# A change to a kernel

A Trainium2 kernel in raw Bass. Each change is traced through the code before it is run; then its result is given, and at the end why.

## The inputs

From the reference program:

~~~python
D_MODEL = 1024
BATCH = 1
SEQ = 512
DEPTH = 1
MIX_WIDTH = D_MODEL
NSA_WIDTH = MIX_WIDTH // 2
NSA_HEAD_DIM = 64
NSA_HEADS = NSA_WIDTH // NSA_HEAD_DIM
NSA_KV_HEADS = 2
NSA_GROUP = NSA_HEADS // NSA_KV_HEADS
NSA_KV_WIDTH = NSA_KV_HEADS * NSA_HEAD_DIM
CMP_STRIDE = 16
CMP_BLOCK = 2 * CMP_STRIDE
CMP_HIDDEN = 4 * NSA_HEAD_DIM
SEL_BLOCK = 64
N_SELECT = 16
WINDOW = 512
Q_BLOCK = 128
FORCED_SCORE = 1.0e4
MLSTM_WIDTH = MIX_WIDTH - NSA_WIDTH
MLSTM_HEADS = 4
MLSTM_V_DIM = MLSTM_WIDTH // MLSTM_HEADS
MLSTM_QK_DIM = MLSTM_V_DIM // 2
MLSTM_QK_WIDTH = MLSTM_HEADS * MLSTM_QK_DIM
MLSTM_CHUNK = 64
CONV_WIDTH = 4
REL_BUCKETS = 32
REL_MAX_DISTANCE = 128
MEM_TOKENS = 256
XATTN_HEADS = 4
XATTN_HEAD_DIM = D_MODEL // XATTN_HEADS
D_FF = -(-8 * D_MODEL // (3 * 256)) * 256
NORM_EPS = 1e-6
NEG_INF = -1.0e30
IN_WIDTH = sum(IN_SIZES)
IN_OFFSETS = tuple(int(o) for o in np.cumsum(IN_SIZES)[:-1])
DEPTH_2 = 2
N_A = DEPTH_2 // 2
N_B = DEPTH_2 - N_A
N_HEADS = 16
def setup_inputs(seed=0):
    out = dict(first_inputs(seed))
    for name, value in second_inputs(seed + 1).items():
        if name != "x":
            out[name + "_2"] = value
    return out
def setup_inputs(seed=0):
    import zlib
    import numpy as np
    out = dict(_drawn_inputs(seed))
    spreads = {}
    factors = {'cmp_pos_k': 8.0,
     'cmp_pos_v': 6.615,
     'conv_b': 5.522,
     'mlstm_norm': 3.57,
     'mix_norm_post': 3.404,
     'xattn_norm_pre': 4.263,
     'mem_norm': 2.747,
     'xattn_norm_post': 4.194,
     'ffn_norm_pre': 3.757,
     'ffn_norm_post': 5.925,
     'ffn1_norm_2': 8.0,
     'mix_norm_2': 8.0,
     'ffn2_norm_2': 8.0,
     'conv_b_pw1_2': 59.51,
     'conv_b_dw_2': 53.205,
     'conv_ln_g_2': 45.592,
     'conv_ln_b_2': 64.0,
     'conv_b_pw2_2': 61.584,
     'kv_norm_2': 26.468,
     'final_norm_2': 8.698}
    for name, (base, spread) in spreads.items():
        noise = np.random.default_rng([zlib.crc32(name.encode()), seed]).standard_normal(out[name].shape)
        drawn = base * np.exp(spread * noise) if base else spread * noise
        out[name] = __import__('jax').numpy.asarray(drawn.astype(out[name].dtype))
    for name, factor in factors.items():
        out[name] = (out[name] * factor).astype(out[name].dtype)
    return out
~~~

## The kernel

This version passes the check below. Parts that the changes do not touch are left out, as marked.

~~~python
import concourse.bass as bass
import numpy as np
from concourse import mybir
from contextlib import ExitStack
P = 128
D, S, MEM, DFF = 1024, 512, 256, 2816
HALF = 256
KC = D // P
FC = DFF // P
TB = S // P
DH = 64
NCMP = S // 16 - 1
# ... lines 13 to 20 stand in the diff
STICKS = {0: (0, S), 1: (S, S - P), 3: (2 * S - P, P), 2: (2 * S, S - 2 * P)}
STICK = 2 * S + S // 2
UNIT = KC * P
RING = 4
DN_KS = [(0, 8), (8, 8), (16, 6)]
GT, MI, MF = 0, 32, 64
HBM_BIAS = P + S
STAGES = [("in", 24, 24), ("cmp", 8, 0), ("out", 8, 8), ("xkv", 16, 16), ("xq", 8, 8), ("xo", 8, 8),
          ("gu0", 44, 44), ("dn0", 24, 8), ("gu1", 44, 44), ("dn1", 24, 8), ("pw1", 16, 16),
          ("pw2", 8, 8), ("gu2", 44, 44), ("dn2", 24, 8), ("kv", 16, 16), ("gu3", 44, 44),
          ("dn3", 24, 8), ("q", 8, 8), ("o", 8, 8), ("gu4", 44, 44), ("dn4", 24, 8)]
OPERANDS = [("mix", 8), ("cmp", 2), ("nsa", 4), ("ml", 4), ("mem", 8), ("xq", 8), ("xo", 8),
            ("gu0", 16), ("gu1", 16), ("pw1", 8), ("pw2", 8), ("gu2", 8), ("kv", 8), ("gu3", 8),
# ... lines 34 to 40 stand in the diff
           ("xattn_norm_post", 8), ("ffn_norm_pre", 8), ("ffn_norm_post", 8), ("ffn1_0", 8),
           ("ffn1_1", 8), ("mix_0", 8), ("mix_1", 8), ("ffn2_0", 8), ("ffn2_1", 8), ("kv_norm", 8),
           ("final_norm", 8), ("b_pw1", 16), ("b_dw", 8), ("ln_g", 8), ("ln_b", 8), ("b_pw2", 8),
           ("w_dw", 8 * TAPS), ("conv_w", 16), ("conv_b", 4), ("mlstm_norm", 4), ("pos_k", 16),
           ("pos_v", 16)]
CONSTS = [("ident", P), ("ones", P), ("minus_ones", P), ("mask_from_query", P), ("minus_from_here", P), ("not_after", P),
          ("pick", 4 * P), ("to_row", 16), ("has_block", 1), ("one", 1), ("zero", 1), ("norm_eps", 1), ("ln_eps", 1)]
def starts(sizes):
    found, at = {}, 0
# ... lines 50 to 52 left out
U0, UNITS = starts(STAGES)
B0, _ = starts([(n, b) for n, _, b in STAGES])
UEND = {n: U0[n] + k for n, k, _ in STAGES}
BEND = {n: B0[n] + b for n, _, b in STAGES}
R0, _ = starts(OPERANDS)
SQ0, _ = starts([(n, sq) for n, sq, _, _ in NORMS])
ACTED0, _ = starts([("gu0", FC), ("gu1", FC), ("pw1", KC), ("gu2", FC), ("gu3", FC), ("gu4", FC)])
SUM0, _ = starts([(n, sums) for n, _, sums, _ in NORMS])
NORM, _ = starts([(n, stats) for n, _, _, stats in NORMS])
VEC, NVEC = starts(VECTORS)
CST, NCST = starts(CONSTS)
def rounds(eng, n, peel=0):
    for i in range(min(peel, n)):
        yield i
    if n > peel:
        with eng.Fori(peel, n) as i:
            yield i
class Steps:
    def __init__(self, eng, sem):
        self.eng, self.sem, self.base, self.n = eng, sem, 0, 0
    def done(self, instruction):
        self.eng.wait_ge(self.sem, self.mark(instruction))
# ... lines 75 to 78 left out
    def loop(self, n, per, peel=0):
        first = self.base + self.n
# ... lines 81 to 85 left out
def block_program(nc, t, out):
    f32, f32r = mybir.dt.float32, mybir.dt.float32r
    ALU, ACT, AX = mybir.AluOpType, mybir.ActivationFunctionType, mybir.AxisListType
    mult, add, sub, amax, amin = ALU.mult, ALU.add, ALU.subtract, ALU.max, ALU.min
    ctx = ExitStack()
    with ctx:
# ... lines 92 to 94 left out
        def sem(name):
            return ctx.enter_context(nc.semaphore(name))
        def dram(name, shape):
            return nc.dram_tensor(name, shape, f32).ap()
        w_raw, w_hi, w_lo = sb("w_raw", RING * UNIT), sb("w_hi", RING * UNIT, f32r), sb("w_lo", RING * UNIT, f32r)
        x = sb("x", KC * S)
        vec, cst = sb("vec", NVEC), sb("cst", NCST)
        rB = sb("rB", S)
        sq, acc = sb("sq", 2 * S), sb("acc", S)
        t0, t1 = sb("t0", S), sb("t1", S)
# ... lines 105 to 111 left out
        with ExitStack() as ph:
# ... lines 113 to 119 left out
            with ExitStack() as q:
                p2 = held(q)
# ... lines 122 to 132 left out
            with ExitStack() as q:
                p2 = held(q)
                rows = p2("rows", 5 * S)
                a_col, decay, weight = p2("a_col", TB * 4), p2("decay", 2 * S), p2("weight", 2 * S)
                diag, floor, h_ml = p2("diag", 2 * P), p2("floor", S), p2("h_ml", 4 * S)
        with ExitStack() as ph:
# ... lines 139 to 141 left out
            kx, vx, qx = p("kx", KC * MEM), p("vx", 2 * D), p("qx", KC * S)
            px, pxT = p("px", 3 * MEM), p("pxT", 2 * 2 * S)
        with ExitStack() as ph:
            p = held(ph)
            o_hi, o_lo = p("o_hi", KC * S, f32r), p("o_lo", KC * S, f32r)
            with ExitStack() as q:
# ... lines 148 to 154 stand in the diff
                s_l, s_w = p2("s_l", 2 * STICK), p2("s_w", 2 * STICK)
                s_later = p2("s_later", 2 * 3 * P)
                ident_b, mask_b = held(q)("ident_b", P, mybir.dt.bfloat16), held(q)("mask_b", P, mybir.dt.bfloat16)
        banks = [ctx.enter_context(nc.psum_tensor(f"bank{i}", [P, 4 * S], f32)) for i in range(2)]
        bank = [banks[i // 4][:, (i % 4) * S:(i % 4 + 1) * S] for i in range(8)]
        bias_dram, qkv_dram = dram("bias_by_distance", (8, HBM_BIAS)), dram("stick_qkv", (KC, P, 3, S))
        raw_in = [sem(f"raw_in{i}") for i in range(RING)]
        w_hi_made, w_lo_made = sem("w_hi_made"), sem("w_lo_made")
        w_used = sem("w_used")
        evacuated = sem("evacuated")
        op_hi, op_lo = sem("op_hi"), sem("op_lo")
        f_hi, f_lo = sem("f_hi"), sem("f_lo")
        squared, summed = sem("squared"), sem("summed")
        stat_done, root_done, r_done = sem("stat_done"), sem("root_done"), sem("r_done")
        vec_in, cst_in, mem_in = sem("vec_in"), sem("cst_in"), sem("mem_in")
        x_in = [sem(f"x_in{i}") for i in range(4)]
        posted = sem("posted")
        y_half, yb_late = sem("y_half"), sem("yb_late")
        x_squared, x_summed = sem("x_squared"), sem("x_summed")
        acted, inner_made, acted_mix, m_out = (sem(n) for n in ("acted", "inner_made", "acted_mix", "ml_out"))
        dve_step, act_step, pe_step = sem("dve_step"), sem("act_step"), sem("pe_step")
        spilled, fetched = ([sem(f"{n}{i}") for i in range(2)] for n in ("spilled", "fetched"))
        rel_in, bias_psum, bias_sb, bias_out, toep_in = (sem(n) for n in ("rel_in", "bias_psum", "bias_sb", "bias_out", "toep_in"))
        v_ready, v_turned, v_stored = sem("v_ready"), sem("v_turned"), sem("v_stored")
        conv_in, gates_in, gates_turned, gates_out = (sem(n) for n in ("conv_in", "gates_in", "gates_turned", "gates_out"))
        gathered, hid_done, hid_bias, hid_act, cmp_proj, cmp_out = (sem(n) for n in ("gathered", "hid_done", "hid_bias", "hid_act", "cmp_proj", "cmp_out"))
        n_q, n_qk, n_add, n_exp, n_scaled, n_turned, n_pT, n_pv = (sem("nsa_" + n) for n in ("q", "qk", "add", "exp", "scaled", "turned", "pT", "pv"))
        m_row, m_col, m_colout, m_bc, m_floor, m_qk, m_diag, m_decay, m_weight, m_pv, m_h, m_sq, m_sum, m_root = (
# ... lines 183 to 190 stand in the diff
        gb_in, bias_fill, pad_done, gather_part, gates_part, m_abs = (sem(n) for n in ("gb_in", "bias_fill", "pad_done", "gather_part", "gates_part", "ml_abs"))
        def cut(tile, k, w=S):
            return tile[:, bass.ds(k * w, w)]
        def col(name, c=0):
            return vec[:, bass.ds(c + VEC[name], 1)]
        def const(name, rows=P, lo=0, hi=None):
            size = dict(CONSTS)[name]
# ... lines 198 to 205 stand in the diff
            return slice(half * n, half * n + n)
        def pair_of(tile, p, half):
            return tile[:, 2 * p * S:(2 * p + 2) * S].rearrange("p (c n) -> p c n", n=S)[:, :, tokens(half)]
        def half_of(tile, c, half):
# ... lines 210 to 216 left out
        def _(sp):
# ... lines 218 to 230 left out
            def stage(name, w):
                w = flat(w)
                q0 = U0[name] // RING
                for it in rounds(sp, w.shape[0] // RING):
                    for j in range(RING):
                        load(j, w[bass.ds(RING * it + j, 1)].rearrange("u p n -> (u p) n"), q0 + it)
            def stage_down(name, w):
                w = flat(w)
                q0 = U0[name] // RING
                for it in rounds(sp, KC // 4):
                    for j in range(12):
                        k0, kn = DN_KS[j % 3]
# ... lines 243 to 288 left out
        def _(pe):
            def columns_by_half(dst, w, o, at, n, start, stop):
                for c in range(0, n, HALF):
                    last = nc.tensor.matmul(dst[:, c:c + HALF], w, o[:, at + c:at + c + HALF], start=start and c == 0,
                                            stop=stop, skip_group_check=True)
                return last
            def unit(q, j, dst, ks, hi, lo, start, stop, n=S, made=None, wait=op_lo):
                slot, q = j % RING, q + j // RING
                pe.wait_ge(w_lo_made, 4 * q + slot + 1)
                for i, k in enumerate(ks):
                    if made is not None:
                        pe.wait_ge(wait, made + k + 1)
                    at = slot * UNIT + i * P
                    parts = ((w_hi, hi), (w_lo, hi), (w_hi, lo))
                    for m, (w, o) in enumerate(parts):
                        last = columns_by_half(dst, w[:, at:at + P], o, k * n, n, start and i == 0 and m == 0,
                                               stop and i == len(ks) - 1 and m == 2)
                last.then_inc(w_used, 1)
            def bank_free(b):
                if not (isinstance(b, int) and b < 4):
                    pe.wait_ge(evacuated, b - 3)
            def feature_sum(name, n=S):
                pe.wait_ge(summed, SUM0[name] + 9)
                nc.tensor.matmul(bank[7][:, 0:n], const("ones"), acc[:, 0:n], start=True, stop=True).then_inc(stat_done, 1)
            def dense(name, hi, lo, operand, norm=None, n=S):
                for it in rounds(pe, stage_blocks[name] // 4, peel=1):
                    for j in range(4):
                        bank_free(B0[name] + 4 * it + j)
                        first = isinstance(it, int) and it == 0 and j == 0
                        unit(U0[name] // 4 + it, j, bank[j], range(KC), hi, lo, True, True, n,
                             made=R0[operand] if first else None)
                        if first and norm:
                            feature_sum(norm, n)
# ... lines 322 to 332 left out
                    last = nc.tensor.matmul(bank[b][:, 0:HALF], const("ones"), sq_x[:, half * S + i * HALF:half * S + (i + 1) * HALF],
                                            start=i == 0, stop=i == 1)
# ... lines 335 to 337 left out
                nc.tensor.matmul(bank[b][:, 0:HALF], const("ones"), acc[:, tokens(half)], start=True, stop=True).then_inc(stat_done, 1)
# ... lines 339 to 533 left out
                nc.tensor.matmul(bank[6 + hd % 2][:, kb * P:S], const("ones"), src, start=kb == 0,
                                 stop=kb == 3).then_inc(m_pv, 1)
# ... lines 536 to 584 left out
            for it in range(2):
                for j in range(4):
                    bank_free(B0["xkv"] + 4 * it + j)
                    unit(U0["xkv"] // 4 + it, j, bank[j], range(KC), m_hi, m_lo, True, True, MEM,
                         made=R0["mem"] if it == 0 and j == 0 else None)
# ... lines 590 to 607 left out
            for s in range(16 + 2):
# ... lines 609 to 617 left out
                if r >= 0:
# ... lines 619 to 626 left out
                    if qb == 3:
                        pe.wait_ge(x_pT, r + 1)
                        for dv in range(2):
                            c = 2 * hd + dv
                            if c >= 2:
                                pe.wait_ge(op_lo, R0["xo"] + c - 1)
                            for k in range(2):
                                last = nc.tensor.matmul(bank[4 + dv][:], vx[:, k * D + c * P:k * D + (c + 1) * P],
                                                        pxT[:, ((hd % 2) * 2 + k) * S:((hd % 2) * 2 + k + 1) * S],
                                                        start=k == 0, stop=k == 1)
                            last.then_inc(x_pv, 1)
            dense_then_halves("xo", h_hi, h_lo, "xo", "post_x")
            dense_after_post("gu0", h_hi, h_lo, "gu0", "post_x")
# ... lines 640 to 676 stand in the diff
            dense("gu3", h_hi, h_lo, "gu3")
            down("dn3", 3)
            dense("q", h_hi, h_lo, "q", "q")
            def stick_scores(it, jj):
# ... lines 681 to 688 left out
                for kb, (at, n) in STICKS.items():
                    nc.tensor.matmul(z[:, at:at + n], kT[rs, kb * P:(kb + 1) * P], qT_[rs, kb * P:S],
                                     start=kb != 3, stop=False, skip_group_check=True)
                    last = nc.tensor.matmul(z[:, at:at + P], mask_b[:], ident_b[:], start=False, stop=False,
                                            skip_group_check=True)
# ... lines 694 to 716 left out
            def stick_values(it, jj):
# ... lines 718 to 723 left out
                src, dst = s_w[:, half * STICK:(half + 1) * STICK], bank[3][half * DH:(half + 1) * DH, :]
# ... lines 725 to 735 left out
            for it in rounds(pe, KC // 2, peel=1):
                first = isinstance(it, int) and it == 0
# ... lines 738 to 751 left out
        def _(act):
            steps = Steps(act, act_step)
            def split(name, it, per, j):
                q, slot = U0[name] // RING + it * (per // RING) + j // RING, j % RING
                if isinstance(q, int) and 4 * q + slot >= UNITS:
                    return
                act.wait_ge(raw_in[slot], 16 * (q + 1))
                if not (isinstance(q, int) and q == 0):
                    act.wait_ge(w_used, 4 * q + slot - 3)
                nc.scalar.activation(cut(w_hi, slot, UNIT), cut(w_raw, slot, UNIT), ACT.Copy).then_inc(w_hi_made, 1)
            def chunk(norm, c, k, gain, src=x, hi=h_hi, n=S):
                if not (isinstance(c, int) and c == 0 and NORM[norm] == 0):
                    act.wait_ge(summed, SUM0[norm] + c)
                nc.scalar.activation(sq[:, (k % 2) * S:(k % 2) * S + n], cut(src, c, n), ACT.Square).then_inc(squared, 1)
                if gain is not None:
                    nc.scalar.activation(cut(hi, c, n), cut(src, c, n), ACT.Copy, scale=col(gain, c)).then_inc(op_hi, 1)
# ... lines 768 to 778 stand in the diff
                        if after:
                            after(it, j)
            def gate_up(name, f, norm, posted_first=False):
                def inner(it, j):
                    if j % 2:
                        c = 2 * it + j // 2
                        act.wait_ge(evacuated, B0[name] + 4 * it + j)
                        nc.scalar.activation(t0[:], t0[:], ACT.Silu).then_inc(acted, 1)
                        act.wait_ge(inner_made, FC * f + c + 1)
                        nc.scalar.activation(cut(a_hi, c), t1[:], ACT.Copy).then_inc(f_hi, 1)
                stage(name, norm, inner, posted_first=posted_first)
            def down(name, norm, gain, src=x):
                def result(it, j):
                    if j % 3 == 2:
                        c = 4 * it + j // 3
                        act.wait_ge(evacuated, B0[name] + c + 1)
                        chunk(norm, c, j // 3, gain, src)
                stage(name, None, result, per=12, peel=2 if name == "dn4" else 0)
            def post_tile(norm, src, dst, gain, c, half=None):
# ... lines 798 to 800 left out
                nc.scalar.activation(dst[:, c * S + at:c * S + at + n], src[:, 0:n], ACT.Copy,
                                     scale=col(gain, c)).then_inc(yb_late if half else evacuated, 1)
            def half_root(name, half, b):
                act.wait_ge(stat_done, NORM[name] + half + 1)
                nc.scalar.activation(rB[:, tokens(half)], bank[b][:, 0:HALF], ACT.Sqrt, scale=1.0 / D,
                                     bias=const("norm_eps")).then_inc(root_done, 1)
            def operand_pair(post, base, gain, half, p):
# ... lines 808 to 812 left out
                dst = cut(sq_x, half) if p == 0 else cut(sq, 1)
# ... lines 814 to 981 left out
                        post_tile("post_ffn", bank[c % 4], yb_h, "ffn_norm_post", c)
            act.wait_ge(y_half, 5)
            post_tile("post_ffn", bank[3], yb_h, "ffn_norm_post", 7, 0)
# ... lines 985 to 989 left out
            act.wait_ge(w_used, UEND["dn0"])
            post_tile("post_ffn", bank[4], yb_h, "ffn_norm_post", 7, 1)
            split("gu1", 0, 4, 3)
            operand_pair("post_ffn", 16, "ffn1_0", 0, 1)
            operand_pair("post_ffn", 16, "ffn1_0", 0, 2)
            half_root("post_ffn", 1, 4)
            operand_pair("post_ffn", 16, "ffn1_0", 0, 3)
# ... lines 997 to 1053 stand in the diff
                for it in rounds(act, 2, peel=1 if m == 1 else 0):
                    for j in range(4):
                        split("kv", it + m0 // 4, 4, j + 2)
                        if m == 1 and isinstance(it, int) and it == 0 and j == 0:
                            root("kv")
                        act.wait_ge(evacuated, B0["kv"] + m0 + 4 * it + j + 1)
                        act.dma_start(qkv_dram[bass.ds(4 * it + j, 1), :, m, :].rearrange("c p n -> (c p) n"),
                                      (t0, t1)[j % 2][:]).then_inc(spilled[j % 2], 16)
            act.wait_ge(w_used, UEND["kv"])
            for c in range(KC):
                nc.scalar.activation(cut(h_hi, c), cut(x, c), ACT.Copy, scale=col("ffn1_1", c)).then_inc(op_hi, 1)
# ... lines 1065 to 1083 left out
            for it in steps.loop(KC // 2, 4, peel=1):
                first = isinstance(it, int) and it == 0
# ... lines 1086 to 1111 left out
        def _(dve):
            steps = Steps(dve, dve_step)
            V = nc.vector
            def split(name, it, per, j):
                q, slot = U0[name] // RING + it * (per // RING) + j // RING, j % RING
                if isinstance(q, int) and 4 * q + slot >= UNITS:
                    return
                dve.wait_ge(w_hi_made, 4 * q + slot + 1)
                V.tensor_tensor(cut(w_lo, slot, UNIT), cut(w_raw, slot, UNIT), cut(w_hi, slot, UNIT).bitcast(f32), sub).then_inc(w_lo_made, 1)
            def lo_part(operand, c, gain, src=x, hi=h_hi, lo=h_lo, n=S):
                dve.wait_ge(op_hi, R0[operand] + c + 1)
                hi_c = cut(hi, c, n).bitcast(f32)
                if gain is None:
                    V.tensor_tensor(cut(lo, c, n), cut(src, c, n), hi_c, sub).then_inc(op_lo, 1)
                else:
                    V.scalar_tensor_tensor(cut(lo, c, n), cut(src, c, n), col(gain, c), hi_c, mult, sub).then_inc(op_lo, 1)
            def factor(name, dst=rB, n=S):
                dve.wait_ge(root_done, NORM[name] + 1)
                return V.reciprocal(dst[:, 0:n], dst[:, 0:n])
            def scaled(dst, src, r=None, by=None):
                r = rB[:] if r is None else r
# ... lines 1133 to 1139 stand in the diff
                    split(name, 0, per, 2)
# ... lines 1141 to 1147 stand in the diff
            def gate_up(name, f, norm, posted_first=False):
                def inner(it, j):
                    c = 2 * it + j // 2
                    b = B0[name] + 4 * it + j
                    src = bank[gu_bank(it, j) if posted_first else j]
                    if j % 2 and not (isinstance(c, int) and FC * f + c == 0):
                        dve.wait_ge(f_lo, FC * f + c)
                    scaled((t0, t1)[j % 2][:], src[:]).then_inc(evacuated, 1)
                    if j % 2:
                        dve.wait_ge(acted, ACTED0[name] + c + 1)
                        dve.wait_ge(evacuated, b + 1)
                        V.tensor_tensor(t1[:], t0[:], t1[:], mult).then_inc(inner_made, 1)
# ... lines 1160 to 1162 left out
            def down(name, operand, gain, by=0.5):
                def result(it, j):
                    if j % 3 == 2:
                        c = 4 * it + j // 3
                        V.scalar_tensor_tensor(cut(x, c), bank[j // 3][:], by, cut(x, c), mult, add).then_inc(evacuated, 1)
                        if gain is None:
                            return
                        lo_part(operand, c, gain)
                stage(name, None, result, per=12, peel=2 if name == "dn4" else 0)
            def post_chunk(c, yb, gain):
                dst = (t0, t1)[c % 2]
# ... lines 1174 to 1178 left out
            def post_pair(yb, made, half, p):
                dve.wait_ge(*made(half, p))
                dst = both((t0, t1)[p % 2][:])
# ... lines 1182 to 1488 left out
            def dn0_made(half, p):
                if half == 0 or p < 3:
                    return evacuated, B0["dn0"] + 2 * p + 2
                return yb_late, 5
            split("gu1", 0, 4, 0)
            post_halves("post_ffn", yb_h, dn0_made, "gu1", "ffn1_0", 1)
# ... lines 1495 to 1558 stand in the diff
                def after(it, j):
                    n = n0 + per_round * it + j
                    if not (isinstance(it, int) and n < 2):
                        dve.wait_ge(spilled[j % 2], 8 * (n - j % 2))
                    scaled((t0, t1)[j % 2][:], bank[j][:], by=by).then_inc(evacuated, 1)
# ... lines 1564 to 1577 left out
            for it in rounds(dve, KC // 2, peel=1):
                first = isinstance(it, int) and it == 0
# ... lines 1580 to 1605 left out
        def _(pool):
            G = nc.gpsimd
# ... lines 1608 to 1610 left out
            def sum_chunks(name, n=S):
                base = SUM0[name]
                if NORM[name]:
                    pool.wait_ge(stat_done, NORM[name])
                G.memset(acc[:, 0:n], 0.0).then_inc(summed, 1)
                for c in range(KC):
                    pool.wait_ge(squared, SQ0[name] + c + 1)
                    pool.wait_ge(summed, base + c + 1)
                    G.tensor_tensor(acc[:, 0:n], acc[:, 0:n], sq[:, (c % 2) * S:(c % 2) * S + n], add).then_inc(summed, 1)
# ... lines 1620 to 1635 left out
            pool.dma_start(toep[:].rearrange("p (h n) -> p h n", n=S),
                           bass.AP(tensor=bias_dram.tensor, offset=1, ap=[[1, P], [HBM_BIAS, 8], [1, S]])).then_inc(toep_in, 16)
            pool.wait_ge(op_lo, R0["ml"] + 4)
            pool.dma_start(mem[:], t["mem"].rearrange("p c n -> p (c n)")).then_inc(mem_in, 16)
            sum_chunks("mem", MEM)
            sum_chunks("post_mix")
            sum_chunks("xq")
# ... lines 1643 to 1665 stand in the diff
            sum_chunks("gu4")
            sum_chunks("final")
_VECTORS = {
    "mix_norm_pre": "mix_norm_pre", "mix_norm_post": "mix_norm_post", "xattn_norm_pre": "xattn_norm_pre",
# ... lines 1670 to 1688 left out
def constants():
    r = np.arange(P)
    one = np.ones((P, P), np.float32)
    made = {
# ... lines 1693 to 1722 left out
    half = lambda m: np.split(m, 2, axis=1)
# ... lines 1724 to 1755 left out
~~~

## The check

Each version is built for the chip and then run in the instruction-level simulator with its race detector on. The run must end, and the outputs must be finite and agree with the reference within bounds. A version can fail by a data race, a semaphore race, a deadlock, NaN or inf, wrong values, a read of memory that it has not written, or a refusal by the build. The simulator fills memory that was never written with NaN and refuses most reads of bytes that still belong to an earlier tile.

## Change 1, to the kernel above

~~~diff
--- before.py
+++ after.py
@@ -13,8 +13,8 @@
 GW = 2 * NCMP + 2
 TAPS = 31
 PAD = TAPS - 1
-TAPS_PE, TAPS_POOL = 8, 7
-TAPS_DVE = TAPS - TAPS_PE - TAPS_POOL
+SHARES = [(6, 12, 13)] * (KC - 2) + [(11, 9, 11)] * 2
+TAPS_PE = max(p for p, _, _ in SHARES)
 NSA_ITEMS = [(half, qb, br) for half in range(2) for qb in range(TB) for br in range(3)]
 FACTOR_BANK = [5, 6, 7, 4]
 NEG = -1.0e30
@@ -34,7 +34,7 @@
             ("q", 8), ("o", 8), ("gu4", 8)]
 WHOLE = {"post_x": 4, "post_ffn": 7}
 NORMS = [("mix", 8, 9, 1), ("mem", 8, 9, 1), ("post_mix", 8, 9, 1), ("xq", 8, 9, 1), ("post_x", 12, 13, 2), ("gu0", 0, 0, 2),
-         ("post_ffn", 9, 10, 2), ("gu1", 0, 0, 2), ("pw1", 8, 9, 1), ("ln_mean", 0, 0, 1), ("ln_var", 8, 9, 1), ("gu2", 8, 9, 1),
+         ("post_ffn", 9, 10, 2), ("gu1", 0, 0, 2), ("pw1", 8, 9, 1), ("ln_mean", 0, 0, 1), ("ln_var", 0, 0, 1), ("gu2", 8, 9, 1),
          ("kv", 8, 9, 1), ("q", 8, 9, 1), ("gu4", 8, 9, 1), ("final", 8, 9, 1)]
 X_PAIRS = {"post_x": 0, "post_ffn": 8}
 VECTORS = [("mix_norm_pre", 8), ("mix_norm_post", 8), ("xattn_norm_pre", 8), ("mem_norm", 8),
@@ -148,7 +148,7 @@
                 p2 = held(q)
                 u_conv, cv = p2("u_conv", KC * (S + PAD)), p2("cv", KC * S)
                 diag_w, c_acc = p2("diag_w", 2 * TAPS_PE * P), p2("c_acc", 2 * S)
-                c_product = p2("c_product", 2 * S)
+                c_product, ln_s = p2("c_product", 4 * S), p2("ln_s", S)
             with ExitStack() as q:
                 p2 = held(q)
                 qkv, v_st = p2("qkv", 2 * 3 * S), p2("v_st", 2 * S)
@@ -183,8 +183,10 @@
             sem("ml_" + n) for n in ("row", "col", "colout", "bc", "floor", "qk", "diag", "decay", "weight", "pv", "h", "sq", "sum", "root"))
         m_soft, m_inv, m_factor, n_seen = sem("ml_soft"), sem("ml_inv"), sem("ml_factor"), sem("nsa_seen")
         x_qk, x_max, x_exp, x_scaled, x_turned, x_pT, x_pv = (sem("x_" + n) for n in ("qk", "max", "exp", "scaled", "turned", "pT", "pv"))
-        c_glu, c_diag, c_pe, c_taps, c_product_made, c_product_used, c_conv, c_cent, c_norm = (
-            sem("c_" + n) for n in ("glu", "diag", "pe", "taps", "product_made", "product_used", "conv", "cent", "norm"))
+        c_glu, c_diag, c_pe, c_taps, c_product_made, c_product_used, c_conv, c_cent, c_norm, c_acc_made, c_sq, c_sums = (
+            sem("c_" + n) for n in ("glu", "diag", "pe", "taps", "product_made", "product_used", "conv", "cent", "norm", "acc_made",
+                                    "sq", "sums"))
+        ln_first, ln_s_made, ln_parts, ln_var_made = sem("ln_first"), sem("ln_s_made"), sem("ln_parts"), sem("ln_var_made")
         s_v, s_vout, s_qk, s_clip, s_soft, s_log, s_sum, s_wt, s_pv, s_const, s_added = (
             sem("st_" + n) for n in ("v", "vout", "qk", "clip", "soft", "log", "sum", "wt", "pv", "const", "added"))
         last_out, out_done, w2_in = sem("last_out"), sem("out_done"), sem("w2_in")
@@ -198,8 +200,15 @@
             return cst[0:rows, CST[name] + lo:CST[name] + (size if hi is None else hi)]
         ident = const("ident")
         ml_rows = [sq[0:4, 0:S], rB[0:4, :], sq[0:4, S:2 * S], acc[0:4, :], t0[0:4, :], t1[0:4, :]]
-        def taps_done(pair, i, s):
-            return 2 * (pair * (TAPS_DVE + 1) + i) + s + 1
+        TAP0, PRODUCT0 = ([sum(share[m] for share in SHARES[:c]) for c in range(KC + 1)] for m in (2, 1))
+        LN_ORDER = [2, 0, 1, 3, 4, 5, 6, 7]
+        def conv_tap(c, k):
+            return u_conv[:, c * (S + PAD) + k:c * (S + PAD) + k + S]
+        def centred(eng, c):
+            if c < 2:
+                eng.wait_ge(c_cent, c + 1)
+            else:
+                eng.wait_ge(c_conv, c + 1)
         stage_blocks = {n: b for n, _, b in STAGES}
         V_IN = [8, 9, 10, 11, 12, 13]
         def tokens(half, n=HALF):
@@ -640,37 +649,67 @@
             down_then_halves("dn0", 0, "post_ffn")
             dense_after_post("gu1", h_hi, h_lo, "gu1", "post_ffn")
             down("dn1", 1)
-            def taps(pair, j):
-                i, c = j // 2, 2 * pair + j // 2
-                if j % 2 == 0:
-                    pe.wait_ge(c_glu, c + 1)
-                    pe.wait_ge(c_diag, c + 1)
-                    if not (isinstance(pair, int) and pair == 0):
-                        pe.wait_ge(c_taps, taps_done(pair - 1, TAPS_DVE, i))
-                for k in range(TAPS_PE * (j % 2) // 2, TAPS_PE * (j % 2 + 1) // 2):
-                    last = nc.tensor.matmul(bank[4 + i][:], diag_w[:, (i * TAPS_PE + k) * P:(i * TAPS_PE + k + 1) * P],
-                                            u_conv[:, bass.ds(c * (S + PAD) + k, S)], start=k == 0, stop=k == TAPS_PE - 1)
-                if j % 2:
-                    last.then_inc(c_pe, 1)
-            for it in rounds(pe, KC // 2, peel=2):
-                first = isinstance(it, int) and it == 0
+            def taps(c):
+                pe.wait_ge(c_glu, c + 1)
+                pe.wait_ge(c_diag, c + 1)
+                if c >= 2:
+                    pe.wait_ge(c_conv, c - 1)
+                n = SHARES[c][0]
+                for k in range(n):
+                    at = (c % 2 * TAPS_PE + k) * P
+                    last = nc.tensor.matmul(bank[4 + c % 2][:], diag_w[:, at:at + P], conv_tap(c, k), start=k == 0, stop=k == n - 1)
+                last.then_inc(c_pe, 1)
+            def first_mean():
+                pe.wait_ge(root_done, NORM["pw1"] + 1)
+                pe.wait_ge(c_conv, 2)
+                for c in range(2):
+                    last = nc.tensor.matmul(bank[7][:], const("ones"), cut(cv, c), start=c == 0, stop=c == 1)
+                last.then_inc(ln_first, 1)
+            def ln_sums(i):
+                c = LN_ORDER[i]
+                if i == 0:
+                    pe.wait_ge(ln_s_made, 1)
+                centred(pe, c)
+                last = nc.tensor.matmul(bank[7][:], const("ones"), cut(cv, c), start=i == 0, stop=i == KC - 1, skip_group_check=True)
+                if i == KC - 1:
+                    last.then_inc(stat_done, 1)
+                pe.wait_ge(c_sq, i + 1)
+                last = nc.tensor.matmul(bank[6][:], const("ones"), sq[:, (i % 2) * S:(i % 2 + 1) * S], start=i == 0,
+                                        stop=i == KC - 1, skip_group_check=True)
+                last.then_inc(stat_done if i == KC - 1 else c_sums, 1)
+            for it in range(KC // 2):
                 for j in range(4):
+                    if it == 2 and j == 2:
+                        first_mean()
+                    if it and j % 2 == 0:
+                        taps(2 * it - 2 + j // 2)
                     bank_free(B0["pw1"] + 4 * it + j)
                     unit(U0["pw1"] // 4 + it, j, bank[j], range(KC), h_hi, h_lo, True, True,
-                         made=R0["pw1"] if first and j == 0 else None)
-                    if first and j == 0:
+                         made=R0["pw1"] if it == 0 and j == 0 else None)
+                    if it == 0 and j == 0:
                         feature_sum("pw1")
-                    if not first:
-                        taps(it - 1, j)
+                    if it == 3:
+                        for i in ((0,), (1, 2), (3,), ())[j]:
+                            ln_sums(i)
+            taps(6)
+            ln_sums(4)
+            taps(7)
+            for i in (5, 6, 7):
+                ln_sums(i)
+            for k in range(KC):
+                pe.wait_ge(op_lo, R0["pw2"] + k + 1)
+                for j in range(4):
+                    if k == 0:
+                        bank_free(B0["pw2"] + j)
+                        pe.wait_ge(w_lo_made, U0["pw2"] + j + 1)
+                    at = j * UNIT + k * P
+                    for m, (w, o) in enumerate(((w_hi, o_hi), (w_lo, o_hi), (w_hi, o_lo))):
+                        last = columns_by_half(bank[j], w[:, at:at + P], o, k * S, S, k == 0 and m == 0, k == KC - 1 and m == 2)
+                    if k == KC - 1:
+                        last.then_inc(w_used, 1)
             for j in range(4):
-                taps(KC // 2 - 1, j)
-            pe.wait_ge(root_done, NORM["pw1"] + 1)
-            for c in range(KC):
-                pe.wait_ge(c_conv, c + 1)
-                last = nc.tensor.matmul(bank[7][:], const("ones"), cut(cv, c), start=c == 0, stop=c == KC - 1)
-            last.then_inc(stat_done, 1)
-            feature_sum("ln_var")
-            dense("pw2", o_hi, o_lo, "pw2")
+                bank_free(B0["pw2"] + 4 + j)
+                unit(U0["pw2"] // 4 + 1, j, bank[j], range(KC), o_hi, o_lo, True, True)
             dense("gu2", h_hi, h_lo, "gu2", "gu2")
             down("dn2", 2)
             dense("kv", h_hi, h_lo, "kv", "kv")
@@ -768,11 +807,11 @@
             def root(name, dst=rB, n=S, eps="norm_eps"):
                 act.wait_ge(stat_done, NORM[name] + 1)
                 nc.scalar.activation(dst[:, 0:n], bank[7][:, 0:n], ACT.Sqrt, scale=1.0 / D, bias=const(eps)).then_inc(root_done, 1)
-            def stage(name, norm=None, after=None, per=4, peel=0, posted_first=False):
+            def stage(name, norm=None, after=None, per=4, peel=0, posted_first=False, ready=0):
                 n_it = (UEND[name] - U0[name]) // per
                 for it in rounds(act, n_it, peel=max(peel, 1 if norm else 0)):
                     for j in range(per):
-                        if not (posted_first and isinstance(it, int) and it == 0):
+                        if not (isinstance(it, int) and it == 0 and (posted_first or j < ready)):
                             split(name, it, per, j + 2)
                         if isinstance(it, int) and it == 0 and j == 0 and norm and not posted_first:
                             root(norm)
@@ -997,57 +1036,82 @@
             second_half("gu1", "post_ffn", 16, "ffn1_0")
             gate_up("gu1", 1, "gu1", posted_first=True)
             down("dn1", "pw1", "mix_0")
-            def products(pair, n0, n1):
-                for n in range(n0, n1):
-                    s, i = divmod(n, TAPS_POOL)
-                    c, k = 2 * pair + s, TAPS_PE + i
-                    at = 2 * TAPS_POOL * pair + n
+            def products(c, i0, i1):
+                p = SHARES[c][0]
+                for i in range(i0, i1):
+                    n = PRODUCT0[c] + i
                     if i == 0:
                         act.wait_ge(c_glu, c + 1)
-                    if not (isinstance(pair, int) and pair == 0 and n < 2):
-                        act.wait_ge(c_product_used, at - 1)
-                    nc.scalar.activation(cut(c_product, n % 2), u_conv[:, bass.ds(c * (S + PAD) + k, S)], ACT.Identity,
-                                         scale=col("w_dw", c * TAPS + k),
+                    if n >= 4:
+                        act.wait_ge(c_product_used, n - 3)
+                    nc.scalar.activation(cut(c_product, n % 4), conv_tap(c, p + i), ACT.Identity, scale=col("w_dw", c * TAPS + p + i),
                                          bias=col("b_dw", c) if i == 0 else const("zero")).then_inc(c_product_made, 1)
-            def diagonals(c, slot):
-                if not (isinstance(c, int) and c < 2):
+            def diagonals(c, k0, k1):
+                if c >= 2 and k0 == 0:
                     act.wait_ge(c_pe, c - 1)
-                for k in range(TAPS_PE):
-                    at = (slot * TAPS_PE + k) * P
+                for k in range(k0, k1):
+                    at = (c % 2 * TAPS_PE + k) * P
                     last = nc.scalar.activation(diag_w[:, at:at + P], ident, ACT.Copy, scale=col("w_dw", c * TAPS + k))
-                last.then_inc(c_diag, 1)
-            def glu(it, j):
-                first = isinstance(it, int) and it == 0
-                if first and j == 0:
-                    act.wait_ge(w_used, UEND["dn1"])
-                if j == 0 and not first:
-                    diagonals(2 * it - 1, 1)
-                if j == 2:
-                    diagonals(2 * it, 0)
-                if not first:
-                    products(it - 1, 2 * TAPS_POOL * j // 4, 2 * TAPS_POOL * (j + 1) // 4)
-                if j % 2:
-                    act.wait_ge(evacuated, B0["pw1"] + 4 * it + j + 1)
-                    nc.scalar.activation(t0[:], t0[:], ACT.Sigmoid, bias=col("b_pw1", 8 + 2 * it + j // 2)).then_inc(acted, 1)
-            stage("pw1", "pw1", glu, peel=2)
-            diagonals(KC - 1, 1)
-            products(KC // 2 - 1, 0, 2 * TAPS_POOL)
+                if k1 == SHARES[c][0]:
+                    last.then_inc(c_diag, 1)
+            def ln_square(i):
+                c = LN_ORDER[i]
+                centred(act, c)
+                if i >= 2:
+                    act.wait_ge(c_sums, i - 1)
+                nc.scalar.activation(sq[:, (i % 2) * S:(i % 2 + 1) * S], cut(cv, c), ACT.Square).then_inc(c_sq, 1)
+            def half_range(n, second):
+                return (n // 2, n) if second else (0, n // 2)
+            act.wait_ge(w_used, UEND["dn1"])
+            for it in range(KC // 2):
+                for j in range(4):
+                    split("pw1", it, 4, j + 2)
+                    if it == 0 and j == 0:
+                        root("pw1")
+                    c = 2 * it - (j < 2)
+                    if c >= 0:
+                        diagonals(c, *half_range(SHARES[c][0], j % 2))
+                    if it == 2 and j == 2:
+                        act.wait_ge(ln_first, 1)
+                        nc.scalar.activation(ln_s[:], bank[7][:], ACT.Copy, scale=1.0 / (2 * P)).then_inc(ln_s_made, 1)
+                    if it:
+                        c = 2 * it - 2 + j // 2
+                        products(c, *half_range(SHARES[c][1], j % 2))
+                    if j % 2:
+                        act.wait_ge(evacuated, B0["pw1"] + 4 * it + j + 1)
+                        nc.scalar.activation(t0[:], t0[:], ACT.Sigmoid, bias=col("b_pw1", 8 + 2 * it + j // 2)).then_inc(acted, 1)
+                    if it == 3:
+                        for i in ((0,), (1, 2), (3,), ())[j]:
+                            ln_square(i)
+            n = SHARES[6][1]
+            for i in range(n):
+                products(6, i, i + 1)
+                diagonals(7, *((i, i + 1) if i < n - 1 else (i, SHARES[7][0])))
+                if i in (2, 4):
+                    split("pw2", 0, 4, 2 + i // 4)
+                if i == 6:
+                    ln_square(4)
+            products(7, 0, 4)
+            ln_square(5)
+            products(7, 4, SHARES[7][1])
+            ln_square(6)
+            ln_square(7)
             act.wait_ge(stat_done, NORM["ln_mean"] + 1)
-            nc.scalar.activation(rB[:], bank[7][:], ACT.Copy, scale=1.0 / D).then_inc(root_done, 1)
-            for c in range(KC):
-                act.wait_ge(c_cent, c + 1)
-                chunk("ln_var", c, c, None, cv)
-            root("ln_var", eps="ln_eps")
+            act.wait_ge(c_glu, KC)
+            nc.scalar.activation(t0[:], bank[7][:], ACT.Copy, scale=1.0 / D).then_inc(ln_parts, 1)
+            nc.scalar.activation(t1[:], bank[7][:], ACT.Square, scale=1.0 / D).then_inc(ln_parts, 1)
+            act.wait_ge(ln_var_made, 1)
+            nc.scalar.activation(rB[:], rB[:], ACT.Sqrt, bias=const("ln_eps")).then_inc(root_done, 2)
             for c in range(KC):
                 act.wait_ge(c_norm, c + 1)
                 steps.done(nc.scalar.activation(cut(cv, c), cut(cv, c), ACT.Silu, scale=col("ln_g", c), bias=col("ln_b", c)))
                 nc.scalar.activation(cut(o_hi, c), cut(cv, c), ACT.Copy).then_inc(op_hi, 1)
-            def result(name, norm, gain):
+            def result(name, norm, gain, ready=0):
                 def after(it, j):
                     act.wait_ge(evacuated, B0[name] + 4 * it + j + 1)
                     chunk(norm, 4 * it + j, j, gain)
-                stage(name, None, after)
-            result("pw2", "gu2", "ffn2_0")
+                stage(name, None, after, peel=1 if ready else 0, ready=ready)
+            result("pw2", "gu2", "ffn2_0", 2)
             gate_up("gu2", 2, "gu2")
             down("dn2", "kv", "kv_norm")
             for m, m0 in ((1, 0), (2, 8)):
@@ -1133,7 +1197,7 @@
                 if by is None:
                     return V.tensor_tensor(dst, src, r, mult)
                 return V.scalar_tensor_tensor(dst, src, by, r, mult, mult)
-            def stage(name, norm, result, per=4, peel=0, count=0, posted_first=False):
+            def stage(name, norm, result, per=4, peel=0, count=0, posted_first=False, ready=0):
                 n_it = (UEND[name] - U0[name]) // per
                 peel = max(peel, 2 if posted_first else 1 if norm else 0)
                 if norm and not posted_first:
@@ -1141,7 +1205,7 @@
                     steps.done(factor(norm))
                 for it in steps.loop(n_it, count, peel):
                     for j in range(per):
-                        if not (norm and isinstance(it, int) and it == 0 and (j == 0 or posted_first)):
+                        if not (isinstance(it, int) and it == 0 and (norm and (j == 0 or posted_first) or j < ready)):
                             split(name, it, per, j + 2)
                         dve.wait_ge(w_used, U0[name] + per * it + j + 1)
                         result(it, j)
@@ -1495,64 +1559,81 @@
             gate_up("gu1", 1, "gu1", posted_first=True)
             down("dn1", "pw1", "mix_0")
             V.memset(u_conv[:].rearrange("p (c n) -> p c n", n=S + PAD)[:, :, 0:PAD], 0.0).then_inc(pad_done, 1)
-            def taps(pair, i0, i1):
-                for i in range(i0, i1):
-                    for s in range(2):
-                        c = 2 * pair + s
-                        cv_c = cut(cv, c)
-                        k = TAPS - TAPS_DVE + i
-                        if i == 0:
-                            dve.wait_ge(c_glu, c + 1)
-                        else:
-                            dve.wait_ge(c_taps, taps_done(pair, i - 1, s))
-                        if i == TAPS_DVE:
+            def taps(c, n0, n1):
+                p, q, d = SHARES[c]
+                own = c >= KC - 2
+                dst = bank[c - (KC - 2)] if own else bank[4 + c % 2]
+                for n in range(n0, n1):
+                    k = p + q + n
+                    if n == 0:
+                        dve.wait_ge(c_glu, c + 1)
+                        if not own:
                             dve.wait_ge(c_pe, c + 1)
-                            done = V.tensor_tensor(cv_c, cv_c, bank[4 + s][:], add)
-                        else:
-                            u, w = u_conv[:, bass.ds(c * (S + PAD) + k, S)], col("w_dw", c * TAPS + k)
-                            if i == 0:
-                                done = V.tensor_scalar(cv_c, u, w, None, mult)
-                            else:
-                                done = V.scalar_tensor_tensor(cv_c, u, w, cv_c, mult, add)
-                        done.then_inc(c_taps, 1)
-            quarters = [(TAPS_DVE + 1) * j // 4 for j in range(5)]
+                    else:
+                        dve.wait_ge(c_taps, TAP0[c] + n)
+                    w = col("w_dw", c * TAPS + k)
+                    if n == 0 and own:
+                        done = V.tensor_scalar(dst[:], conv_tap(c, k), w, None, mult)
+                    else:
+                        done = V.scalar_tensor_tensor(dst[:], conv_tap(c, k), w, dst[:], mult, add)
+                    done.then_inc(c_taps, 1)
+                if n1 < d:
+                    return
+                dve.wait_ge(c_taps, TAP0[c] + d)
+                a = cut(c_acc, c % 2)
+                if c < 2:
+                    dve.wait_ge(c_product_used, PRODUCT0[c + 1])
+                else:
+                    dve.wait_ge(c_acc_made, c - 1)
+                if own:
+                    steps.done(V.tensor_tensor(a, dst[:], a, add))
+                    dve.wait_ge(c_pe, c + 1)
+                V.tensor_tensor(cut(cv, c), bank[4 + c % 2][:], a, add).then_inc(c_conv, 1)
             split("pw1", 0, 4, 2)
             steps.done(factor("pw1"))
             dve.wait_ge(pad_done, 3)
-            for it in rounds(dve, KC // 2, peel=1):
-                first = isinstance(it, int) and it == 0
+            for it in range(KC // 2):
                 for j in range(4):
-                    if not (first and j == 0):
+                    if it or j:
                         split("pw1", it, 4, j + 2)
-                    if not first:
-                        taps(it - 1, quarters[j], quarters[j + 1])
-                    if j == 2 or j == 0 and not first:
+                    if it:
+                        c = 2 * it - 2 + j // 2
+                        half = SHARES[c][2] // 2
+                        taps(c, *((half, SHARES[c][2]) if j % 2 else (0, half)))
+                    if j == 2 or j == 0 and it:
                         dve.wait_ge(c_glu, 2 * it + j // 2)
                     dve.wait_ge(w_used, U0["pw1"] + 4 * it + j + 1)
                     scaled((t1, t0)[j % 2][:], bank[j][:]).then_inc(evacuated, 1)
                     if j % 2:
                         c = 2 * it + j // 2
                         dve.wait_ge(acted, ACTED0["pw1"] + c + 1)
-                        V.scalar_tensor_tensor(u_conv[:, bass.ds(c * (S + PAD) + PAD, S)], t1[:], col("b_pw1", c), t0[:],
-                                               add, mult).then_inc(c_glu, 1)
-            taps(KC // 2 - 1, 0, TAPS_DVE + 1)
-            dve.wait_ge(root_done, NORM["ln_mean"] + 1)
-            dve.wait_ge(c_conv, KC)
-            for c in range(KC):
-                V.tensor_tensor(cut(cv, c), cut(cv, c), rB[:], sub).then_inc(c_cent, 1)
+                        V.scalar_tensor_tensor(conv_tap(c, PAD), t1[:], col("b_pw1", c), t0[:], add, mult).then_inc(c_glu, 1)
+            taps(6, 0, SHARES[6][2])
+            for u in (2, 3):
+                split("pw2", 0, 4, u)
+            taps(7, 0, SHARES[7][2])
+            dve.wait_ge(stat_done, NORM["ln_var"] + 1)
+            dve.wait_ge(ln_parts, 2)
+            V.scalar_tensor_tensor(rB[:], bank[6][:], 1.0 / D, t1[:], mult, sub).then_inc(ln_var_made, 1)
+            def centre(c):
+                steps.done(V.tensor_tensor(cut(cv, c), cut(cv, c), t0[:], sub))
+            for c in range(2):
+                centre(c)
             steps.done(factor("ln_var"))
             for c in range(KC + 1):
                 if c < KC:
                     V.tensor_tensor(cut(cv, c), cut(cv, c), rB[:], mult).then_inc(c_norm, 1)
+                if c + 2 < KC:
+                    centre(c + 2)
                 if c:
                     lo_part("pw2", c - 1, None, cv, o_hi, o_lo)
-            def result(name, operand, gain, bias):
+            def result(name, operand, gain, bias, ready=0):
                 def after(it, j):
                     c = 4 * it + j
                     V.scalar_tensor_tensor(cut(x, c), bank[j][:], 0.0 if bias is None else col(bias, c), cut(x, c), add, add).then_inc(evacuated, 1)
                     lo_part(operand, c, gain)
-                stage(name, None, after)
-            result("pw2", "gu2", "ffn2_0", "b_pw2")
+                stage(name, None, after, peel=1 if ready else 0, ready=ready)
+            result("pw2", "gu2", "ffn2_0", "b_pw2", 2)
             gate_up("gu2", 2, "gu2")
             down("dn2", "kv", "kv_norm")
             def spill(n0, per_round, by=None):
@@ -1643,23 +1724,25 @@
             sum_post("post_x")
             sum_post("post_ffn")
             sum_chunks("pw1")
-            for pair in range(KC // 2):
-                for c in (2 * pair, 2 * pair + 1):
-                    acc_c = cut(c_acc, c % 2)
-                    for i in range(1, TAPS_POOL):
-                        n = c * TAPS_POOL + i
-                        if i > 1:
-                            pool.wait_ge(c_product_used, n)
-                        elif pair:
-                            pool.wait_ge(c_conv, c - 1)
-                        pool.wait_ge(c_product_made, n + 1)
-                        G.tensor_tensor(acc_c, cut(c_product, (n - 1) % 2) if i == 1 else acc_c, cut(c_product, n % 2),
-                                        add).then_inc(c_product_used, 2 if i == 1 else 1)
-                for c in (2 * pair, 2 * pair + 1):
-                    pool.wait_ge(c_taps, taps_done(pair, TAPS_DVE, c % 2))
-                    pool.wait_ge(c_product_used, (c + 1) * TAPS_POOL)
-                    G.tensor_tensor(cut(cv, c), cut(cv, c), cut(c_acc, c % 2), add).then_inc(c_conv, 1)
-            sum_chunks("ln_var")
+            for c in range(KC):
+                acc_c = cut(c_acc, c % 2)
+                for i in range(1, SHARES[c][1]):
+                    n = PRODUCT0[c] + i
+                    if i > 1:
+                        pool.wait_ge(c_product_used, n)
+                    elif c >= 2:
+                        pool.wait_ge(c_conv, c - 1)
+                    pool.wait_ge(c_product_made, n + 1)
+                    G.tensor_tensor(acc_c, cut(c_product, (n - 1) % 4) if i == 1 else acc_c, cut(c_product, n % 4),
+                                    add).then_inc(c_product_used, 2 if i == 1 else 1)
+                if c >= 2:
+                    pool.wait_ge(ln_s_made, 1)
+                    pool.wait_ge(c_product_used, PRODUCT0[c + 1])
+                    G.tensor_tensor(acc_c, acc_c, ln_s[:], sub).then_inc(c_acc_made, 1)
+                if c == 3:
+                    for first in range(2):
+                        pool.wait_ge(ln_first, 1)
+                        G.tensor_tensor(cut(cv, first), cut(cv, first), ln_s[:], sub).then_inc(c_cent, 1)
             sum_chunks("gu2")
             sum_chunks("kv")
             sum_chunks("q")
~~~

### Trace

1. Hunks in order.
   - `SHARES` replaces the fixed tap split: six chunks (6,12,13), two chunks (11,9,11).
   - `NORMS` sets `ln_var` to zero squares and sums.
   - `diag_w` grows to 2*11*P, `c_product` to 4S, and `ln_s` is new.
   - New semaphores are `c_acc_made`, `c_sq`, `c_sums`, `ln_first`, `ln_s_made`, `ln_parts`, `ln_var_made`.
   - New helpers are `TAP0`, `PRODUCT0`, `LN_ORDER`, `conv_tap`, `centred`.
   - PE: `taps` on banks 4/5, `first_mean` on bank 7, `ln_sums` on banks 7 and 6, and a k-outer first half of `pw2`.
   - ACT: `products`, `diagonals`, `ln_square`, the `ln_s` evacuation, and `ready` in `stage`.
   - DVE: taps accumulate in PSUM (banks 4/5, or 0/1 for chunks 6 and 7), then the variance and centring.
   - Pool: `c_acc` sums, the subtraction of `ln_s`, and `c_cent`.

2. Indices. 6+12+13 = 31 and 11+9+11 = 31. `PRODUCT0` is 0,12,24,...,72,81,90 and `TAP0` is 0,13,26,...,78,89,100. PE takes taps 0..p-1, products p..p+q-1, DVE the rest, so each tap is covered once. The bias enters with product i = 0.

3. Space. The conv tiles take u_conv 17344, cv 16384, diag_w 11264, c_acc 4096, c_product 8192 and ln_s 2048, which is 59328 bytes per partition, 9216 more than before. With `o_hi`/`o_lo` (32768), the ring (49152), `x` (16384), `vec` 1888, `cst` 5204 and the small tiles (12288), the printed sum is 177012. Tiles such as `h_hi`, `a_hi` and `sq_x` are declared in lines left out, so the total cannot be formed.

4. Product ring. Does product n overwrite a slot that Pool still needs? `if n >= 4: act.wait_ge(c_product_used, n - 3)`. For n = 4 the wait is 1, and Pool's first add increments by 2 after reading products 0 and 1. For n = 24 the wait is 21. Per chunk Pool adds 2 + (q-2) = q, so the count matches `PRODUCT0`. The slot is released by that wait.

5. Diagonals. `c = 2 * it - (j < 2)`: it=0 j=2,3 gives chunk 0; it=1 gives 1 then 2; it=2 gives 3 then 4; it=3 gives 5 then 6. Chunk 2 rewrites slot 0 and waits `c_pe` ≥ 1, after PE's taps(0). The increments fall only at `k1 == SHARES[c][0]`, one per chunk.

6. PSUM banks 4/5. PE's taps(c) waits `c_conv` ≥ c-1 for c ≥ 2, so chunk c-2 has been read out. DVE's first tap waits `c_pe` ≥ c+1 before it touches the bank. The two engines meet on one bank only across those waits. Each DVE operation has at most one PSUM tensor input, which the Trainium skill's PSUM page allows. Every later tap waits `c_taps`, so its read of its predecessor is ordered too.

7. Start-up, it=0 and it=1. At it=0 DVE evacuates four blocks and makes `c_glu` 1 and 2. At it=1 j=0, PE taps(0) needs `c_glu` 1 and `c_diag` 1, both supplied in it=0. ACT runs products(0) at j=0,1 and Pool sums them. At j=1 DVE ends taps(0) with `c_product_used` ≥ 12, since c < 2; no `ln_s` is involved. At j=3 taps(1) ends with ≥ 24. `c_conv` reaches 2, and it=1 completes.

8. Middle trip, it=2. Which instructions supply `ln_s`? ACT: `if it == 2 and j == 2: act.wait_ge(ln_first, 1)` followed by the activation that increments `ln_s_made`. PE issues `first_mean` also at it=2 j=2. Its waits, `root_done` and `c_conv` ≥ 2, are met by step 7.
   - Who needs `ln_s`? Pool at `if c >= 2: pool.wait_ge(ln_s_made, 1)`, and only after that does it increment `c_acc_made`. The first such chunk is c=2.
   - Who needs `c_acc_made`? DVE at the end of `taps`: `else: dve.wait_ge(c_acc_made, c - 1)`, for c=2 the value 1.
   - When? `c = 2 * it - 2 + j // 2`; at it=2 j=0 and j=1 this is chunk 2, with halves (0,6) and (6,13). At j=1, n1 = 13 equals d, so `if n1 < d: return` does not leave, and DVE waits for `c_acc_made` 1 at it=2 j=1.

9. Can ACT reach it=2 j=2 while DVE stands there? ACT at it=2 j=1 runs its split, diagonals(3), products(2, 6..12), then `if j % 2: act.wait_ge(evacuated, B0["pw1"] + 4 * it + j + 1)`, the value B0+10. That is block 9. DVE evacuates it with `scaled((t1, t0)[j % 2][:], bank[j][:]).then_inc(evacuated, 1)`, placed after `taps(...)` in the same trip, it=2 j=1. DVE has therefore raised the count only to B0+9, from block 8 at j=0.
   - The cycle is DVE (`c_acc_made` ≥ 1), Pool (`ln_s_made` ≥ 1), ACT (`evacuated` ≥ B0+10), DVE.

10. Does anything else break it? `c_acc_made` is incremented only at Pool's `G.tensor_tensor(acc_c, acc_c, ln_s[:], sub)`. `ln_s_made` has only the one ACT line. In `pw1`, `evacuated` comes only from DVE's `scaled`. ACT's printed increments of it, in `post_tile`, belong to earlier stages, and the removed code used the same absolute value B0+4*it+j+1. PE's own progress does not help: after `first_mean` it may set `ln_first`, but ACT is a stream behind its own wait and cannot skip to the next trip. No timing avoids the cycle, since each edge is program order or a semaphore with one source.

11. Remaining places.
   - Pool subtracts `ln_s` from cv 0 and 1 at c=3 after `ln_first`, so PE has read them.
   - Chunks 6 and 7 use banks 0 and 1 after DVE's own evacuation of them, and `pw2` writes there only after `op_lo` ≥ R0["pw2"]+1.
   - `ln_sums` reads cv under `centred`, and `sq` slots are guarded by `c_sq` and `c_sums`.
   - In the tail, bank 7 and bank 6 each raise `stat_done`, and `root_done` rises by 2, matching two stats. These lie beyond the stall.

12. Weighing. The cycle of steps 8 and 9 is met on every schedule at the third trip of `pw1`, before any of the new layer-norm arithmetic can be compared. The space sum of step 3 stays open but the printed lines do not show an overflow. The forecast is that the run stops with DVE, Pool and ACT waiting on one another, and PE and the later stages behind them.

Verdict before the run: it deadlocks (chance of passing: 4 in 100).

### Result

The version deadlocked.

~~~text
DeadlockException: Deadlock detected!
simulate(): machine quiescent with 10 timeline(s) still parked — deadlock:
  Core 0: ACT waits for DVE, DVE waits for PL, PL waits for ACT.
  The program has branches, so an instruction said to be still to come may never run.
  Core 0: ACT is stuck at I-17591 (Activation, kernel.py:1082): evacuated (Sem107) is 177 and must be >= 178. DVE I-21397 (TensorTensor, kernel.py:1198) would add 1, but comes 1 instruction after I-21395, where DVE is stuck; 70 more instructions would add to it.
  Core 0: DVE is stuck at I-21395 (TensorTensor, kernel.py:1591): c_acc_made (Sem200) is 0 and must be >= 1. PL I-23257 (TensorTensor, kernel.py:1741) would add 1, but comes 1 instruction after I-23256, where PL is stuck; 5 more instructions would add to it.
  Core 0: PL is stuck at I-23256 (EventSemaphore, just before kernel.py:1741): ln_s_made (Sem204) is 0 and must be >= 1. ACT I-17600 (Activation, kernel.py:1076) would add 1, but comes 6 instructions after I-17591, where ACT is stuck.
  Core 0: PE is stuck at I-9115 (EventSemaphore, just before kernel.py:660): c_glu (Sem191) is 4 and must be >= 5. DVE I-21399 (TensorScalarPtr, kernel.py:1610) w
~~~

## Trying a fix

Steps 8 and 9 found it: ACT's `evacuated` 177 of 178, DVE's `c_acc_made` 0 of 1 and Pool's `ln_s_made` 0 of 1 are that cycle. PE's line is cut. The repair must supply `ln_s` before ACT's wait at it=2, j=1; `first_mean` must precede it.

~~~diff
--- before.py
+++ after.py
@@ -680,5 +680,5 @@
             for it in range(KC // 2):
                 for j in range(4):
-                    if it == 2 and j == 2:
+                    if it == 2 and j == 1:
                         first_mean()
                     if it and j % 2 == 0:
@@ -1072,5 +1072,5 @@
                     if c >= 0:
                         diagonals(c, *half_range(SHARES[c][0], j % 2))
-                    if it == 2 and j == 2:
+                    if it == 2 and j == 1:
                         act.wait_ge(ln_first, 1)
                         nc.scalar.activation(ln_s[:], bank[7][:], ACT.Copy, scale=1.0 / (2 * P)).then_inc(ln_s_made, 1)
~~~

At it=2, j=1 PE needs only `c_conv` 2, which DVE raises at it=1, j=3, before its wait on `c_acc_made`. ACT then copies `ln_s` ahead of its `evacuated` wait, so Pool and DVE proceed. Chunk 3 and the tail traced by hand show no second cycle, and counts and space are unchanged. What remains is a race or a wrong value that the stall hid, such as in the variance tail. Chance of passing: 85 in 100.

The patched version passed the check.

The pass confirms that the patched order ends the stall and that the tail runs clean in the simulator; it was not run on a chip. It cures the fault. Two words are too strong. "must supply `ln_s`" is one way: DVE's wait could follow `scaled`. "needs only `c_conv` 2" omits `root_done`, already met. By the code ACT's move alone suffices, since PE reaches `first_mean` at it=2, j=2 without ACT, but only the two moves together were run. PE's move brings `first_mean`'s waits ahead of block 9's matmuls.

## Why change 1 failed

The deciding rule comes from the code and is confirmed by the message: an in-order stream must not wait for something that depends on its own later instruction. Before the change DVE's `taps` had no wait on Pool, which added its sum to `cv` itself, and the mean came after the loop. A chip would hang too; the Trainium skill's page on debugging hangs lists unsatisfiable semaphore waits as a cause.

The trace in hindsight. The verdict was right, and steps 8 and 9 decided it. Step 6's `c_pe` wait at the first tap holds only for chunks 0 to 5; for chunks 6 and 7 it stands before the last add. Step 10's remark that PE may set `ln_first` fits: PE is parked wanting `c_glu` 5, which is `taps(4)` at `it == 3`, past `first_mean`. The build found space, which step 3 left open because tile declarations are left out. The tail of step 11 was not reached in the failing run; the patched version ran through it with those waits unchanged and passed.

To carry over. When a reduction step is put inside a software-pipelined loop, check for each new wait whether its producer, on another engine, sits behind a wait for something the waiting engine issues later in the same trip.
